# A change to a kernel

A Trainium2 kernel in raw Bass. Each change is traced through the code before it is run; then its result is given, and at the end why.

## The inputs

From the reference program:

~~~python
D_MODEL = 2048
BATCH = 1
SEQ = 256
DEPTH = 1
DEC_BATCH = 8
DEC_SEQ = 1
PAST_LEN = 2048
PAGE_SIZE = 128
D_CONV = D_MODEL // 2
CONV_W = 3
N_HEADS = 8
DK = D_MODEL // 32
DV = 2 * DK
QK_W = N_HEADS * 2 * DK
V_W = N_HEADS * DV
ROT_DIM = DK // 4
ROPE_THETA = 500000.0
N_MEM = 256
MEM_HEADS = 4
MEM_HD = D_MODEL // 8
CROSS_W = MEM_HEADS * MEM_HD
N_BRANCH = 3
N_KEYS = 128
N_EXPERTS = N_KEYS * N_KEYS
PEER_HEADS = 8
PEER_TOPK = 16
D_KEY = 256
Q_BLOCK = 128
PEER_BLOCK = 128
EPS = 1e-6
NEG_INF = -1e30
IN_WIDTHS = (D_CONV, D_CONV, D_CONV, QK_W, QK_W, V_W, CROSS_W, N_BRANCH * D_MODEL)
IN_COLS = sum(IN_WIDTHS)
SPLIT_POINTS = tuple(int(s) for s in np.cumsum(IN_WIDTHS)[:-1])
kernel_name = "hybrid_conv_diffattn_mem_peer_step"
~~~

The reference program's inputs, by name, type and shape:

~~~text
x_prompt: float32 [1, 256, 2048]
x_sample: float32 [8, 1, 2048]
mem_prompt: float32 [1, 256, 2048]
cache_k: float32 [1, 160, 128, 8, 128]
cache_v: float32 [1, 160, 128, 8, 128]
page_table: int32 [8, 16]
state_conv: float32 [1, 8, 2, 1024]
cache_mem_k: float32 [1, 8, 256, 4, 256]
cache_mem_v: float32 [1, 8, 256, 4, 256]
norm1_w: float32 [1, 2048]
w_in: float32 [1, 2048, 13312]
conv_w: float32 [1, 3, 1024]
q_norm_w: float32 [1, 64]
k_norm_w: float32 [1, 64]
lambda_q1: float32 [1, 64]
lambda_k1: float32 [1, 64]
lambda_q2: float32 [1, 64]
lambda_k2: float32 [1, 64]
subln_w: float32 [1, 128]
mem_norm_w: float32 [1, 2048]
w_mem_kv: float32 [1, 2048, 2048]
mq_norm_w: float32 [1, 256]
mk_norm_w: float32 [1, 256]
w_conv_out: float32 [1, 1024, 2048]
w_diff_out: float32 [1, 1024, 2048]
w_cross_out: float32 [1, 1024, 2048]
w_o: float32 [1, 2048, 2048]
norm2_w: float32 [1, 2048]
w_peer_q: float32 [1, 2048, 2048]
sub_keys: float32 [1, 2, 128, 128]
peer_u: float32 [1, 16384, 2048]
peer_v: float32 [1, 16384, 2048]
~~~

## The kernel

This version passes the check below. Parts that the changes do not touch are left out, as marked.

~~~python
from contextlib import ExitStack, contextmanager
import numpy as np
import concourse.bass as bass
from concourse import mybir
F32 = mybir.dt.float32
I32 = mybir.dt.int32
U32 = mybir.dt.uint32
ALU = mybir.AluOpType
ACT = mybir.ActivationFunctionType
X = mybir.AxisListType.X
ds = bass.ds
P = 128
D = 2048
KC = D // P
TP, TS = 256, 8
NT = TP + TS
DC = D // 2
BC = DC // P
HEADS, DK, DV = 8, 64, 128
MH, MD, NM = 4, 256, 256
PAGES, PAGE = 16, 128
# ... lines 22 to 28 left out
TILES = [(0, P), (P, P), (TP, TS)]
class Steps:
    def __init__(self, eng, sem):
        self.eng, self.sem, self.base, self.k = eng, sem, 0, 0
    def run(self, ins):
        ins.then_inc(self.sem, 1)
        self.k += 1
    def settle(self):
        self.eng.wait_ge(self.sem, self.base + self.k)
    def reach(self, k):
        self.eng.wait_ge(self.sem, self.base + k)
# ... lines 40 to 43 left out
    def loop(self, n, per):
        base, k = self.base, self.k
        with self.eng.Fori(0, n) as i:
            self.base, self.k = base + (i * per + k), 0
            yield i
            assert self.k == per, f"the body has {self.k} steps, not {per}"
        self.base, self.k = base, k + n * per
def build(nc, A, O):
# ... lines 52 to 66 left out
    with ctx:
# ... lines 68 to 71 left out
        ps = ctx.enter_context(nc.psum_tensor("ps", [P, 8, 512], F32))
        wring = sb("wring", [P, NR, KC, BLK])
        bregion = sb("bregion", [P, 4096])
        ring4 = sb("ring4", [P, 4, DC])
# ... lines 76 to 79 left out
        S = sb("S", [P, TS, PAGES, 2 * HEADS])
# ... lines 81 to 91 left out
        x_rows, h2_rows = rows[:, :, 0:D], rows[:, :, D:2 * D]
# ... lines 93 to 100 left out
        colrows, lam4 = work[0:72, 0:P], work[:, P:P + 4 * DK].rearrange("p (a n) -> p a n", a=4)
# ... lines 102 to 141 left out
        ident = sb("ident", [P, P])
        ones = sb("ones", [P, P])
        cols = sb("cols", [P, 72])
        stT = sb("stT", [P, BC, 2 * TS])
# ... lines 146 to 149 left out
        zst = sb("zst", [P, 2, NT])
        stat = sb("stat", [P, 64])
        pt = sb("pt", [1, TS * PAGES], I32)
        Sm = sb("Sm", [P, TS, 2, MH])
        small = sb("small", [P, 5, P])
        head_rows, halves, half_rows = stat[:, 48:48 + HEADS], stat[:, 56:58], stat[:, 32:40]
# ... lines 156 to 162 stand in the diff
            exp_in exp_out sum_in sum_full a_ready tt_full qk_T s_full sm_ready exp_ready
            p_ready at_full at_ready o_full attn_done vpage_used vo_ready sub_in sub_full sub_scaled
            gate_full gate_done y_full y_taken merge_ready x_again h2_ready h2T_full h2T_taken
            sk_in sk_full sk_ready gate_in gate_out idx_ready sT_full sT_in u_used a_in a_out w_ready
# ... lines 167 to 173 stand in the diff
        k_landed = [sem(f"k_landed{i}") for i in range(8)]
        v_landed = [sem(f"v_landed{i}") for i in range(11)]
        qb_landed = [sem(f"qb_landed{i}") for i in range(2)]
        u_landed = [sem(f"u_landed{i}") for i in range(4)]
# ... lines 178 to 200 left out
        selfA = small[:, 4, 64:128].rearrange("p (h b) -> p h b", h=HEADS)
        def first_unit(a):
            return 2 * a + 2
        ATTN = MH + HEADS
        AREA = ps[:, 3:6, :].rearrange("p a b -> p (a b)")
# ... lines 206 to 217 stand in the diff
                for r in range(NR):
                    if before:
                        sp.wait_ge(s[before[0]], before[1] - 2 * (NR - 1 - r))
                    fetch(r, src, col + r * BLK)
                with sp.Fori(0, n // NR - 1) as i:
                    for r in range(NR):
                        sp.wait_ge(s["chunk_full"], i * (2 * NR) + (c0 + 2 * r + 2))
# ... lines 225 to 228 left out
            def gate_weights(b, n, r, i=0):
                sp.wait_ge(s["y_full"], i * (2 * NR) + (16 * b + 2 * n - 2))
                fetch(r, w_in, i * (NR * BLK) + (gate_col[b] + n * BLK))
            def branch_weights(b, n, r, i=0):
                sp.dma_start(bwring[:, r], w_br[b][:, :, ds(i * (NR * BLK) + n * BLK, BLK)]).then_inc(bw_landed[r], 16)
            for b in range(3):
                if b == 0:
                    sp.wait_ge(s["chunk_full"], C_O - 2)
                    fetch(0, w_in, gate_col[b])
                    sp.wait_ge(s["chunk_full"], C_O)
# ... lines 239 to 245 left out
                with sp.Fori(0, 8 // NR - 1) as i:
# ... lines 247 to 251 left out
            sp.wait_ge(s["y_ready"], 1)
            sp.dma_start(O["y_prompt"][0, 0:P, :], x_rows[:, 0, :]).then_inc(s["y_stored"], 16)
            sp.wait_ge(s["y_ready"], 2)
            sp.dma_start(O["y_sample"].rearrange("b t d -> (b t) d"), x_rows[0:TS, 2, :]).then_inc(s["y_stored"], 16)
            for q in range(4):
                sp.wait_ge(s["y_part"], q + 1)
                sp.dma_start(O["y_prompt"][0, P:2 * P, q * 512:(q + 1) * 512], x_rows[:, 1, q * 512:(q + 1) * 512]).then_inc(s["y_stored"], 16)
            sp.wait_ge(s["y_stored"], 96)
        @block.gpsimd
        def _(pool):
            st = Steps(pool, s["pool_done"])
            pool.sem_inc(s["kpage_used"], 8)
# ... lines 264 to 269 stand in the diff
            for dst, name in ((qn_w, "q_norm_w"), (kn_w, "k_norm_w"), (mq_w, "mq_norm_w"), (mk_w, "mk_norm_w")):
                pool.dma_start(dst[:, :], A[name][0:1, :].to_broadcast([P, dst.shape[1]])).then_inc(s["small_in"], 16)
            pool.dma_start(sub_w[:, :], A["subln_w"].rearrange("a p -> p a")).then_inc(s["small_in"], 16)
            for j, name in enumerate(("lambda_q1", "lambda_k1", "lambda_q2", "lambda_k2")):
# ... lines 274 to 284 stand in the diff
            pool.wait_ge(s["pt_in"], 16)
            pool.wait_ge(s["st_full"], 1)
            pool.wait_ge(s["small_in"], 80)
# ... lines 288 to 298 left out
            def multiply_pages(i, g):
                par, half = g // 4, g % 2
                pool.wait_ge(qb_landed[par], i * 16 + 16)
                for r in (1, 3):
                    pool.wait_ge(k_landed[4 * half + r], i * 64 + 16 * (g // 2 + 1))
                    st(nc.gpsimd.tensor_tensor(kpages[4 * half + r], kpages[4 * half + r], qb[:, par, :], ALU.mult))
                    pool.sem_inc(s["kprod_ready"], 1)
            load_pages(0, 0)
            with st.loop(TS // 2 - 1, 16) as i:
# ... lines 308 to 317 left out
            with pool.Fori(0, TS // 2) as i:
                for par in range(2):
# ... lines 320 to 322 left out
                    for t in range(2):
                        pool.wait_ge(s["kpage_used"], i * 4 + (TS * PAGES + 4 + 2 * par + t + 1))
                        pool.dma_start(ring4[:, 2 * par + t, :], cmem_k[ds(b * NM + t * P, P), :]).then_inc(k_landed[2 * par + t], 16)
# ... lines 326 to 334 left out
            pool.dma_start(O["conv_sample"][0, :, 0, :], A["state_conv"][0, :, 1, :]).then_inc(s["conv_stored"], 16)
# ... lines 336 to 363 left out
            for t in range(2):
                st(nc.gpsimd.affine_select(out=mask[:, t, :], in_=mask[:, t, :], compare_op=ALU.is_ge, fill=NEG,
                                           base=t * P, pattern=[[-1, TP]], channel_multiplier=1))
            pool.sem_inc(s["consts"], 1)
# ... lines 368 to 374 left out
            pool.dma_start(x_rows[:, 0:2, :], A["x_prompt"][0].rearrange("(t p) d -> p t d", p=P)).then_inc(s["x_again"], 16)
            pool.wait_ge(s["vpage_used"], VPAGES)
            pool.dma_start(x_rows[0:TS, 2, :], A["x_sample"].rearrange("b t d -> (b t) d")).then_inc(s["x_again"], 16)
            st(nc.gpsimd.iota(iota_i, pattern=[[1, TOPK]], base=0, channel_multiplier=0))
            pool.sem_inc(s["consts"], 1)
# ... lines 380 to 382 left out
            pool.dma_start(n2_w, A["norm2_w"][0:1, :].to_broadcast([P, D])).then_inc(s["n2_in"], 16)
            pool.dma_start(sk_rows, A["sub_keys"][0].rearrange("c k d -> k c d")).then_inc(s["sk_in"], 16)
            def gather(table, dst, idx, landed):
                pool.sem_inc(s["gather_turn"], 1)
# ... lines 387 to 428 left out
                pool.wait_ge(s["u_used"], U_SLOTS + j // 2 + 1)
                gather(peer_v, u_slots[(U_SLOTS + j // 2) % UR], picks(2 * PH - 1, j + 1), u_landed[(U_SLOTS + j // 2) % UR])
            pool.wait_ge(s["qk_stored"], 64)
# ... lines 432 to 459 stand in the diff
                    last = mm(ps[:, (2 * r + c) % 4, 0:NT], wring[:, r, k, c * P:(c + 1) * P], rhs[:, k, :], start=(k == 0), stop=(k == KC - 1))
                last.then_inc(s["chunk_full"], 1)
            def linear(g0, n_blocks, c0, rhs, turn=None):
# ... lines 463 to 472 left out
            def turner(c0, m0):
                def turn(q, m):
                    pe.wait_ge(s["chunk_taken"], m + (c0 + 4 + 1))
                    pe.wait_ge(s["rows_taken"], m + (m0 + 1))
                    for t, (first, n) in enumerate(TILES):
                        last = nc.tensor.transpose(ps[0:n, 4 + q % 2, t * P:(t + 1) * P], zst[:, q % 2, first:first + n], ident[:, :])
# ... lines 479 to 485 stand in the diff
                    pe.wait_ge(s["xT_taken"], BC + k - 3)
                transpose_rows(h2_rows, k, 4 + k % 4, TILES[0:2]).then_inc(s["xT_full"], 1)
            pe.wait_ge(s["xT_taken"], BC + KC)
            linear(G_QKV + 4, 12, C_QKV + 8, hT, turner(C_QKV + 8, R_QKV + 8))
            linear(G_CONV, 12, C_CONV, hT)
            def conv_state():
                pe.wait_ge(s["conv_ready"], 1)
                pe.wait_ge(s["rows_taken"], 32 + 2)
                for j in range(BC):
                    last = nc.tensor.transpose(ps[0:2 + TS, 6 + j // 4, (j % 4) * P:(j % 4 + 1) * P], conv[:, BC + j, TP - 2:NT], ident[:, :])
                last.then_inc(s["cs_full"], 1)
            def own_scores():
                pe.wait_ge(s["self_in"], 1)
                mm(ps[:, 3, 0:P], ones[0:TS, :], small[0:TS, 0, :], start=True, stop=True).then_inc(s["self_full"], 1)
            def turn_maxima(m, n):
                pe.wait_ge(s["max_full"], m + 1)
                nc.tensor.transpose(ps[0:n, 6, 0:P], small[:, 1, 0:n], ident[:, :]).then_inc(s["max_diag"], 1)
            def spread_maxima(m, n):
                pe.wait_ge(s["mb_full"], m + 1)
                mm(ps[:, 6, P:P + n], ones[0:n, :], small[0:n, 2, 0:n], start=True, stop=True).then_inc(s["max_diag"], 1)
            def sum_partitions(m, n):
                pe.wait_ge(s["sum_in"], m + 1)
                mm(ps[:, 7, P:P + n], ones[:, :], small[:, 1, 0:n], start=True, stop=True).then_inc(s["sum_full"], 1)
# ... lines 509 to 577 left out
            def outputs_of(a):
                pe.wait_ge(s["at_ready"], a + 1)
                v, col, n = (mkv, DC + a * MD, 2) if a < MH else (rows, 2 * DC + (a - MH) * DV, 1)
                for f in range(n):
                    for k in range(2):
                        last = mm(AREA[:, 512 + f * 256:512 + (f + 1) * 256], v[:, k, col + f * P:col + (f + 1) * P],
                                  temp[:, 1536 + k * 256:1536 + (k + 1) * 256], start=(k == 0), stop=(k == 1))
                last.then_inc(s["o_full"], 1)
            def own_values(q):
                pe.wait_ge(s["gate_done"], q + 2)
                for h in range(HEADS):
                    last = mm(ps[:, (q + 1) % 2, NT + h * TS:NT + (h + 1) * TS], rows[0:TS, 2, 2 * DC + h * DV:2 * DC + (h + 1) * DV],
                              selfA[0:TS, h, :], start=True, stop=True)
                last.then_inc(s["own_values_done"], 1)
            def value_round(n):
# ... lines 593 to 595 left out
                elif n < MEM_ROUNDS:
                    pe.wait_ge(s["sums_masked"], n)
                elif n % 4 == 0:
                    pe.wait_ge(s["sums_masked"], MEM_ROUNDS + (n - MEM_ROUNDS) // 4)
                for p in pages:
                    pe.wait_ge(v_landed[page_slot(p)], 16 * (page_use(p) + 1))
                for q in range(2):
                    for p in pages:
                        g = p % 4
                        if p < MEM_PAGES:
                            w, first, final = Sm[:, p // 2, p % 2, :], True, True
                        else:
                            d = p - MEM_PAGES
                            w, first, final = Ad[:, d // PAGES, d % PAGES, :], n % 4 == 0, n % 4 == 3
                        last = mm(ps[g * QUAD:g * QUAD + w.shape[1], 6 + q, :], w, v_slots[page_slot(p)][:, q * 512:(q + 1) * 512], start=first, stop=final)
                        if q == 1:
# ... lines 612 to 618 stand in the diff
                last.then_inc(s["columns_done"], 1)
            def sub_sums(h0):
                pe.wait_ge(s["sub_in"], 1)
                for h in range(h0, h0 + 4):
                    if h >= 4:
                        pe.wait_ge(s["sub_taken"], h - 3)
                    mm(ps[:, 4 + h % 4, 0:NT], ones[:, :], sq_mkv[:, h * NT:(h + 1) * NT], start=True, stop=True).then_inc(s["sub_full"], 1)
# ... lines 626 to 640 stand in the diff
                a = (q - 2) // 2
                if 0 <= a < ATTN:
                    if (q % 2, k) == (0, 0):
                        turn_in(a)
# ... lines 645 to 662 left out
            for q in range(32):
# ... lines 664 to 668 left out
                if q == 7:
                    pe.wait_ge(s["columns_kept"], 1)
                if 9 <= q < 13:
                    pe.wait_ge(s["columns_kept"], q - 7)
                if 14 <= q < 30 and q % 2 == 0:
                    pe.wait_ge(s["columns_kept"], 1 + MEM_ROUNDS + (q - 12) // 2)
# ... lines 675 to 686 left out
            for k in range(KC):
                if k >= 4:
                    pe.wait_ge(s["h2T_taken"], k - 3)
                transpose_rows(x_rows, k, 4 + k % 4, TILES).then_inc(s["h2T_full"], 1)
# ... lines 691 to 731 left out
            for v in range(PH * TOPK):
                if v == TURN:
                    pe.wait_ge(s["sT_in"], 1)
                    nc.tensor.transpose(ps[:, 4, 0:TS], own_idx_f[0:TS, :], ident[0:TS, 0:TS])
                    nc.tensor.transpose(ps[:, 4, TS:2 * TS], gates[0:TS, 2, :], ident[0:TS, 0:TS]).then_inc(s["sT_full"], 1)
# ... lines 737 to 741 left out
            for b in range(TS):
                v = own_v_slot(b)
                pe.wait_ge(e_landed[v % ER], 16 * (v // ER + 1))
                for q in range(4):
                    last = mm(ps[0:TS, 4 + q, :], wz[:, b, :], e_slots[v % ER][:, q * 512:(q + 1) * 512], start=(b == 0), stop=(b == TS - 1))
# ... lines 747 to 752 left out
        def _(act):
            st = Steps(act, s["act_done"])
            A_ = nc.scalar.activation
            act.sem_inc(s["chunk_taken"], 4)
            act.sem_inc(s["gate_done"], 2)
            junk = cflat[:, 0:D]
            def square_sums(tiles):
                for col, src, n in tiles:
                    st(A_(junk[0:n], src, ACT.Square, accum_out=stat[0:n, col:col + 1]))
            def root(n, ap):
                act.wait_ge(s["sqrt_in"], n)
# ... lines 764 to 773 stand in the diff
                st(A_(hT[:, k, :], ps[:, k % 8, 0:NT], ACT.Copy, scale=cols[:, k:k + 1]))
                act.sem_inc(s["xT_taken"], 1)
            act.wait_ge(s["mem_in"], 16)
            square_sums([(3 + t, h2_rows[:, t, :], P) for t in range(2)])
            act.sem_inc(s["x_ss"], 1)
            root(2, stat[:, 3:5])
            act.wait_ge(s["lam_pre"], 1)
            st(A_(lam[:, 0:2], lam[:, 0:2], ACT.Exp))
            act.sem_inc(s["lam_exp"], 1)
            def to_stage(n_chunks, c0, m0):
                with st.loop(n_chunks // 4, 4) as i:
                    for q in range(4):
                        act.wait_ge(s["chunk_full"], i * 4 + (c0 + q + 1))
                        act.wait_ge(s["rows_taken"], i * 4 + (m0 + q + 1))
                        st(A_(zst[:, q % 2, :], ps[:, q, 0:NT], ACT.Copy))
                        act.sem_inc(s["chunk_taken"], 1)
            def to_rows(n_chunks, c0, m0, out, col):
                act.wait_ge(s["rows_taken"], m0 + 2)
                with st.loop(n_chunks // 4, 12) as i:
                    for q in range(4):
                        act.wait_ge(s["chunk_full"], i * 4 + (c0 + q + 1))
                        st(A_(zst[:, q % 2, :], ps[:, q, 0:NT], ACT.Copy))
                        act.sem_inc(s["chunk_taken"], 1)
                        act.wait_ge(s["tr_full"], i * 4 + (m0 + q + 1))
                        at = ds(i * (4 * P) + (col + q * P), P)
                        st.run(A_(out[:, 0:2, at], ps[:, 4 + q % 2, 0:2 * P].rearrange("p (t n) -> p t n", t=2), ACT.Copy))
                        st(A_(out[0:TS, 2, at], ps[0:TS, 4 + q % 2, 2 * P:3 * P], ACT.Copy))
                        act.sem_inc(s["rows_taken"], 1)
            to_stage(8, C_QKV, R_QKV)
            for k in range(KC, 2 * KC):
                if k == KC + 8:
                    root(3, small[:, 3, 0:48])
                act.wait_ge(s["xT_full"], k + 1)
                st(A_(memT[:, k - KC, :], ps[:, 4 + k % 4, 0:NM], ACT.Copy, scale=cols[:, k:k + 1]))
                act.sem_inc(s["xT_taken"], 1)
            to_rows(24, C_QKV + 8, R_QKV + 8, rows, DC)
            def conv_chunks(i0, n):
                with st.loop(n, 4) as i:
                    for q in range(4):
                        act.wait_ge(s["chunk_full"], i * 4 + (C_CONV + 4 * i0 + q + 1))
                        st(A_(cflat[:, ds(i * (4 * NT) + (4 * i0 + q) * NT, NT)], ps[:, q, 0:NT], ACT.Copy))
                        act.sem_inc(s["chunk_taken"], 1)
            conv_chunks(0, 6)
            act.wait_ge(s["token_done"], 2 + TS)
            def memory_chunk(i, q):
                act.wait_ge(s["chunk_full"], i * 4 + (C_MEM + q + 1))
                st(A_(mkv[:, q % 2, ds(i * (2 * BLK) + (q // 2) * BLK, BLK)], ps[:, q % 4, 0:BLK], ACT.Copy))
                act.sem_inc(s["chunk_taken"], 1)
# ... lines 822 to 829 left out
            def sigmoid(q):
# ... lines 831 to 833 left out
                act.sem_inc(s["gate_done"], 1)
            def keep_turned(a):
# ... lines 836 to 838 left out
                act.sem_inc(s["qk_T"], 1)
            def exponentials(a):
                u = a % 2
                act.wait_ge(s["sm_ready"], a + 1)
                for n in range(2 if a < MH else 4):
                    if a < MH:
                        dst, src, scale = temp[:, 1024 + n * 256:1024 + (n + 1) * 256], AREA[:, 1024 + n * 256:1024 + (n + 1) * 256], MD ** -0.5
                    else:
                        dst, scale = temp[:, 512 + n * 256:512 + (n + 1) * 256], DK ** -0.5
# ... lines 848 to 851 left out
                act.sem_inc(s["exp_ready"], 1)
            def keep_weights(a):
                act.wait_ge(s["at_full"], a + 1)
                st(A_(temp[:, 1536:2048], AREA[:, 0:512], ACT.Copy))
                act.sem_inc(s["at_ready"], 1)
            def keep_output(a):
# ... lines 858 to 863 left out
                act.sem_inc(s["o_taken"], 1)
            def sample_exponentials():
# ... lines 866 to 868 left out
                act.sem_inc(s["exp_out"], 1)
            def memory_exponentials():
                act.wait_ge(s["exp_in"], 2)
                st(A_(Sm_f, Sm_f, ACT.Exp, scale=MD ** -0.5))
                act.sem_inc(s["exp_out"], 1)
# ... lines 874 to 892 left out
            act.sem_inc(s["attn_done"], 1)
            def gates_of(first, n):
                with st.loop(n // 4, 4) as i:
                    for q in range(4):
                        act.wait_ge(s["gate_full"], i * 4 + (first + q + 1))
                        act.wait_ge(s["y_taken"], i * 4 + (first + q + 1))
                        st(A_(zst[:, q % 2, :], ps[:, q % 2, 0:NT], ACT.Sigmoid))
                        act.sem_inc(s["gate_done"], 1)
            gates_of(32, 16)
            to_stage(16, C_O, R_O)
            for k in range(KC):
                act.wait_ge(s["h2T_full"], k + 1)
                st(A_(hT[:, k, :], ps[:, 4 + k % 4, 0:NT], ACT.Copy, scale=cols[:, 56 + k:57 + k]))
                act.sem_inc(s["h2T_taken"], 1)
            act.wait_ge(s["x1_rows"], 1)
            square_sums([(t, x_rows[0:n, t, :], n) for t, (_, n) in enumerate(TILES)])
            act.sem_inc(s["n2_ss"], 1)
# ... lines 910 to 912 left out
            def activations(g):
                act.wait_ge(s["a_in"], g + 1)
                st(A_(act_g[:, g % 4, :], act_a[:, g % 4, :], ACT.Gelu))
                act.sem_inc(s["a_out"], 1)
            def winners(g):
# ... lines 918 to 920 left out
                act.sem_inc(s["gate_out"], 1)
            def own_winners():
                act.wait_ge(s["own_gate_in"], 1)
                st(A_(win_v[:, 2, :], own_shifted, ACT.Exp, scale=stat[:, 2:3]))
                act.sem_inc(s["own_gate_out"], 1)
            def own_activations():
                act.wait_ge(s["own_a_in"], 1)
                st(A_(own_g, own_a, ACT.Gelu))
                act.sem_inc(s["own_a_out"], 1)
            def diagonal(v):
# ... lines 931 to 939 left out
                act.sem_inc(s["diag_ready"], 1)
            def diagonals(first, last):
                for v in range(first, last):
# ... lines 943 to 960 left out
        def _(dve):
            st = Steps(dve, s["dve_done"])
            V = nc.vector
            TT, TSC, STT, CP, RED, REC = V.tensor_tensor, V.tensor_scalar, V.scalar_tensor_tensor, V.tensor_copy, V.tensor_reduce, V.reciprocal
            def signal(name, n=1):
                dve.sem_inc(s[name], n)
            def root(n):
                signal("sqrt_in")
                dve.wait_ge(s["sqrt_out"], n)
            signal("rows_taken", 2)
# ... lines 971 to 979 stand in the diff
            st.settle()
            def row_factors(n, ap):
                dve.wait_ge(s["x_ss"], n)
                st(TSC(ap, ap, 1.0 / D, EPS, ALU.mult, ALU.add))
# ... lines 984 to 1003 stand in the diff
            st(RED(lam[:, 0:1], lam4[:, 0, :], X, ALU.add))
            st(RED(lam[:, 1:2], lam4[:, 2, :], X, ALU.add))
            signal("lam_pre")
            row_factors(2, stat[:, 3:5])
            for t in range(2):
                st.run(TSC(h2_rows[:, t, :], h2_rows[:, t, :], stat[:, 3 + t:4 + t], None, ALU.mult))
            st.settle()
            signal("x_scaled")
            dve.wait_ge(s["lam_exp"], 1)
            st(TT(lam[:, 2:3], lam[:, 1:2], lam[:, 0:1], ALU.subtract))
            st(TSC(lam[:, 3:4], lam[:, 2:3], LAM_INIT, None, ALU.subtract))
            dve.wait_ge(s["xT_full"], KC)
            st(V.memset(rows[:, 2, :], 0.0))
            def rows_from(n_chunks, m0, out, add=False):
                with st.loop(n_chunks // 4, 8) as i:
                    for q in range(4):
# ... lines 1020 to 1026 left out
                        else:
                            st.run(CP(out[:, 0:2, at], src))
                            st(CP(out[0:TS, 2, at], own))
                        signal("rows_taken")
            rows_from(8, R_QKV, rows)
            dve.wait_ge(s["small_in"], 80)
            dve.wait_ge(s["rope_in"], 16)
# ... lines 1034 to 1110 left out
            for step in steps:
                for j in range(BC):
                    st.run(step(j))
                st.settle()
            st(TT(conv[:, 0:BC, :], conv[:, 0:BC, :], conv[:, 2 * BC:3 * BC, :], ALU.mult))
            signal("conv_ready")
            b0, b1, b2, b3, b4 = [small[:, n, :] for n in range(5)]
            st(TT(prod[0:TS], rows[0:TS, 2, 0:DC], rows[0:TS, 2, DC:2 * DC], ALU.mult))
            st(RED(b4[0:TS, 0:16], prod[0:TS].rearrange("p (g w) -> p g w", w=DK), X, ALU.add))
            st(TT(b0[0:TS].rearrange("p (b c) -> p b c", b=TS), b4[0:TS, 0:16].unsqueeze(1).broadcast_to([TS, TS, 16]),
                  ident[0:TS, 0:TS].unsqueeze(2).broadcast_to([TS, TS, 16]), ALU.mult))
# ... lines 1122 to 1124 left out
            st(RED(c3(b1), by_page, X, ALU.max))
            def memory_key_norm():
                dve.wait_ge(s["chunk_taken"], C_MEM + 8 + 4)
                sqm = cflat[:, 2 * BC * NT:2 * BC * NT + D].rearrange("p (t n) -> p t n", t=2)
                mk = mkv[:, :, 0:DC]
                st(TT(sqm, mk, mk, ALU.mult))
                st(RED(b3[:, 0:8], cflat[:, 2 * BC * NT:2 * BC * NT + D].rearrange("p (g w) -> p g w", w=MD), X, ALU.add))
                st(TSC(b3[:, 0:8], b3[:, 0:8], 1.0 / MD, EPS, ALU.mult, ALU.add))
                root(5)
                st(REC(b3[:, 0:8], b3[:, 0:8]))
                mk4 = mk.rearrange("p t (g w) -> p t g w", w=MD)
                st(TT(mk4, mk4, b3[:, 0:8].rearrange("p (t g) -> p t g", t=2).unsqueeze(3).broadcast_to([P, 2, 4, MD]), ALU.mult))
                for t in range(2):
                    st.run(TT(mk4[:, t], mk4[:, t], mk_w[:, :].unsqueeze(1).broadcast_to([P, 4, MD]), ALU.mult))
# ... lines 1139 to 1145 stand in the diff
                        dve.wait_ge(k_landed[2 * par + t], i * 16 + (16 * 16 + 16))
                        st(TT(prods[t], ring4[:, 2 * par + t, :], qb[:, par, :], ALU.mult))
# ... lines 1148 to 1153 stand in the diff
            def turned_maxima(m, n):
                dve.wait_ge(s["max_diag"], 2 * m + 1)
                st(RED(stat[0:n, 40:41], ps[0:n, 6, 0:P], X, ALU.max))
                st(TSC(b2[0:n, 0:n], ident[0:n, 0:n], stat[0:n, 40:41], None, ALU.mult))
                signal("mb_full")
            def spread_maxima(m, n):
                dve.wait_ge(s["max_diag"], 2 * m + 2)
                st(CP(b3[:, 0:n], ps[:, 6, P:P + n]))
            over_pages = lambda ap: c3(ap).unsqueeze(2).broadcast_to([P, TS, PAGES, 16])
# ... lines 1163 to 1173 stand in the diff
                st(TT(b0, b0, b3, ALU.subtract))
                signal("exp_in")
            def page_sums():
                dve.wait_ge(s["exp_out"], 1)
                st(RED(c3(b1), by_page, X, ALU.add))
                signal("sum_in")
            def probabilities():
                dve.wait_ge(s["sum_full"], 1)
                st(TT(b1, ps[:, 7, P:2 * P], b0, ALU.add))
                st(REC(b1, b1))
                odd = b1.rearrange("p (a c) -> p a c", c=2)[:, :, 1:2]
                st(TSC(odd, odd, lam[:, 3:4], None, ALU.mult))
                st.run(TT(S[:, :, :, :], S[:, :, :, :], over_pages(b1), ALU.mult))
                st(TT(b0, b0, b1, ALU.mult))
                ob = b0.rearrange("p (a c) -> p a c", c=2)
                st(TT(b4[:, 0:64].unsqueeze(2), ob[:, :, 0:1], ob[:, :, 1:2], ALU.add))
                st(TT(selfA[0:TS], b4[0:TS, 0:64].rearrange("p (b h) -> p h b", b=TS),
                      ident[0:TS, 0:TS].unsqueeze(1).broadcast_to([TS, HEADS, TS]), ALU.mult))
                st(TT(m3, mem3[:, :, 0, :], mem3[:, :, 1, :], ALU.max))
                signal("max_full")
# ... lines 1194 to 1221 left out
            def maxima_of(a):
                u = a % 2
                dve.wait_ge(s["s_full"], a + 1)
                if a < MH:
                    n, scale = 2, MD ** -0.5
                    st(RED(stat[:, 16 * u:16 * u + n], AREA[:, 1024:1536].rearrange("p (a n) -> p a n", a=2), X, ALU.max))
                else:
                    n, scale = 4, DK ** -0.5
# ... lines 1230 to 1233 left out
                st(TSC(stat[:, 16 * u + 4:16 * u + 4 + n], stat[:, 16 * u:16 * u + n], -scale, None, ALU.mult))
                signal("sm_ready")
            def normalise(a):
                u = a % 2
                dve.wait_ge(s["exp_ready"], a + 1)
                if a < MH:
                    st(REC(stat[:, 16 * u + 12:16 * u + 14], stat[:, 16 * u + 8:16 * u + 10]))
                    for t in range(2):
                        part = temp[:, 1024 + t * 256:1024 + (t + 1) * 256]
                        st.run(TSC(part, part, stat[:, 16 * u + 12 + t:16 * u + 13 + t], None, ALU.mult))
                    st.settle()
                else:
                    r4 = stat[:, 16 * u + 12:16 * u + 16]
                    st(REC(r4, stat[:, 16 * u + 8:16 * u + 12]))
                    st(TSC(r4[:, 1:4:2], r4[:, 1:4:2], lam[:, 3:4], None, ALU.mult))
                    parts = [temp[:, 512 + n * 256:512 + (n + 1) * 256] for n in range(4)]
                    for t in range(2):
                        st.run(TSC(parts[2 * t], parts[2 * t], r4[:, 2 * t:2 * t + 1], None, ALU.mult))
# ... lines 1252 to 1256 left out
            def mask_sums(m):
                heads = MH if m < MEM_ROUNDS else HEADS
                dve.wait_ge(s["vpage_used"], 4 * (m + 1) if m < MEM_ROUNDS else MEM_PAGES + PAGES * (m - MEM_ROUNDS + 1))
                if m:
                    dve.wait_ge(s["columns_done"], m)
# ... lines 1262 to 1269 stand in the diff
                st(CP(oT_diff[:, :, TP:NT], ps[:, (q + 1) % 2, NT:NT + 64].rearrange("p (h b) -> p h b", b=TS)))
                signal("columns_kept")
            def keep_columns(q, m):
                dve.wait_ge(s["columns_done"], m + 1)
                if m < MEM_ROUNDS:
                    for f in range(2):
                        st.run(CP(oT_mem[:, f:BC:2, TP + 2 * m:TP + 2 * m + 2], ps[:, (q + 1) % 2, NT + 8 * f:NT + 8 * f + 8].rearrange("p (b h) -> p h b", b=2)))
                    st.settle()
                else:
                    own = oT_diff[:, :, TP + m - MEM_ROUNDS:TP + m - MEM_ROUNDS + 1]
                    st(TT(own, own, ps[:, (q + 1) % 2, NT:NT + BC].unsqueeze(2), ALU.add))
                signal("columns_kept")
            def subln_squares():
                dve.wait_ge(s["o_taken"], ATTN)
                st(TT(sq_mkv[:, 0:BC * NT], of, of, ALU.mult))
                signal("sub_in")
            def subln_means(h0):
                for h in range(h0, h0 + 4):
                    dve.wait_ge(s["sub_full"], h + 1)
                    st(TSC(sq_mkv[:, h * NT:(h + 1) * NT], ps[:, 4 + h % 4, 0:NT], 1.0 / DV, EPS, ALU.mult, ALU.add))
                    signal("sub_taken")
            def subln_factors(h0):
                part = sq_mkv[:, h0 * NT:(h0 + 4) * NT]
                st(REC(part, part))
            st.run(TT(head_rows, ident[:, 0:HEADS], ident[:, QUAD:QUAD + HEADS], ALU.add))
            st.run(V.memset(halves, 0.0))
            st.run(TSC(sub_w[:, :], sub_w[:, :], 1.0 - LAM_INIT, None, ALU.mult))
            st.settle()
            st.run(TT(head_rows, head_rows, ident[:, 2 * QUAD:2 * QUAD + HEADS], ALU.add))
            st.run(V.memset(halves[0:64, 0:1], 1.0))
            st.run(V.memset(halves[64:P, 1:2], 1.0))
            st.settle()
            st(TT(head_rows, head_rows, ident[:, 3 * QUAD:3 * QUAD + HEADS], ALU.add))
# ... lines 1303 to 1309 stand in the diff
            exponents()
            maxima_of(0)
            page_sums()
# ... lines 1313 to 1324 left out
            for q in range(6, 32):
# ... lines 1326 to 1330 left out
                if a < ATTN and q % 2 == 0:
                    if a == MH:
                        dve.wait_ge(s["consts"], 2)
# ... lines 1334 to 1389 left out
            dve.wait_ge(s["consts"], 3)
# ... lines 1391 to 1541 left out
def kernel(**inputs):
# ... lines 1543 to 1545 left out
    arrays, A, O = {}, {}, {}
    for name, a in list(inputs.items()) + [("rope_tab", rope_table())]:
        a = np.ascontiguousarray(a)
        arrays[f"in_{name}_dram"] = a
        A[name] = nc.dram_tensor(f"in_{name}_dram", a.shape, mybir.dt.from_np(a.dtype), kind="ExternalInput").ap()
    for name, shape in _OUTS:
        O[name] = nc.dram_tensor(f"out_{name}_dram", shape, F32, kind="ExternalOutput").ap()
# ... lines 1553 to 1555 left out
~~~

## The check

Each version is built for the chip and then run in the instruction-level simulator with its race detector on. The run must end, and the outputs must be finite and agree with the reference within bounds. A version can fail by a data race, a semaphore race, a deadlock, NaN or inf, wrong values, a read of memory that it has not written, or a refusal by the build. The simulator fills memory that was never written with NaN and refuses most reads of bytes that still belong to an earlier tile.

## Change 1, to the kernel above

~~~diff
--- before.py
+++ after.py
@@ -156,7 +156,7 @@
         own_sum = mq_w[:, :]
         mask = small[:, 0:4, :].rearrange("p a b -> p (a b)").rearrange("p (t n) -> p t n", t=2)
         Sm_f = Sm[:, :, :, :].rearrange("p a b c -> p (a b c)")
-        names = """consts x_in x_clear xT_taken2 mem_in cols_in st_in small_in lam_in rope_in pt_in x_ss x_scaled xT_full xT_taken
+        names = """consts x_in x_in1 x_in2 x_ss2 x_clear xT_taken2 mem_in cols_in st_in small_in lam_in rope_in pt_in x_ss x_scaled xT_full xT_taken
             cols_full cols_ready st_full chunk_full chunk_taken tr_full rows_taken kprod_ready
             scores_clear q_ready qk_stored q_scratch kpage_used token_done conv_ready cs_full cs_rows
             conv_stored sqrt_in sqrt_out mk_ready mkv_stored self_full self_in max_full max_diag mb_full
@@ -167,7 +167,7 @@
             own_idx_ready own_gate_in own_gate_out own_a_in own_a_out own_w_ready spread_full spread_used y_part
             diag_ready v_used yo_full y_ready y_stored zero_ready dve_done act_done pool_done
             n2_in lam_pre lam_exp x1_rows n2_ss o_taken own_values_done
-            sums_masked columns_done columns_kept sub_taken gather_turn loop_turn""".split()
+            sums_masked sums_added columns_done columns_kept sub_taken gather_turn loop_turn""".split()
         s = {n: sem(n) for n in names}
         w_landed = [sem(f"w_landed{i}") for i in range(NR)]
         bw_landed = [sem(f"bw_landed{i}") for i in range(NR)]
@@ -206,12 +206,13 @@
         block = ctx.enter_context(nc.Block())
         @block.sync
         def _(sp):
+            sp.dma_start(x_rows[:, 0, :], A["x_prompt"][0, 0:P, :]).then_inc(s["x_in"], 16)
+            sp.dma_start(x_rows[:, 1, :], A["x_prompt"][0, P:2 * P, :]).then_inc(s["x_in1"], 16)
+            sp.dma_start(x_rows[0:TS, 2, :], A["x_sample"].rearrange("b t d -> (b t) d")).then_inc(s["x_in2"], 16)
             sp.dma_start(colrows[0:16, :], A["norm1_w"][0].rearrange("(k p) -> k p", p=P)).then_inc(s["cols_in"], 16)
             sp.dma_start(colrows[16:32, :], A["mem_norm_w"][0].rearrange("(k p) -> k p", p=P)).then_inc(s["cols_in"], 16)
             sp.dma_start(colrows[32:56, :], A["conv_w"][0].rearrange("w (k p) -> (w k) p", p=P)).then_inc(s["cols_in"], 16)
             sp.dma_start(colrows[56:72, :], A["norm2_w"][0].rearrange("(k p) -> k p", p=P)).then_inc(s["cols_in"], 16)
-            sp.dma_start(x_rows[:, 0:2, :], A["x_prompt"][0].rearrange("(t p) d -> p t d", p=P)).then_inc(s["x_in"], 16)
-            sp.dma_start(x_rows[0:TS, 2, :], A["x_sample"].rearrange("b t d -> (b t) d")).then_inc(s["x_in"], 16)
             def fetch(r, src, col):
                 sp.dma_start(wring[:, r], src[:, :, ds(col, BLK)]).then_inc(w_landed[r], 16)
             def stream(n, src, col, c0, before):
@@ -264,6 +265,13 @@
             pool.sem_inc(s["u_used"], UR)
             pool.sem_inc(s["v_used"], ER)
             pool.sem_inc(s["token_done"], 2)
+            st(nc.gpsimd.memset(ident[:, :], 0.0))
+            st(nc.gpsimd.affine_select(out=ident[:, :], in_=ident[:, :], compare_op=ALU.not_equal, fill=1.0, base=0,
+                                       pattern=[[-1, P]], channel_multiplier=1))
+            st(nc.gpsimd.memset(ones[:, :], 1.0))
+            pool.sem_inc(s["consts"], 1)
+            pool.wait_ge(s["x_in"], 16)
+            pool.wait_ge(s["x_in1"], 16)
             pool.dma_start(pt[:, :], A["page_table"].rearrange("(a b) n -> a (b n)", a=1)).then_inc(s["pt_in"], 16)
             st_rows = ring4[0:2 * TS, 0, :]
             pool.dma_start(st_rows, A["state_conv"][0].rearrange("b t c -> (b t) c")).then_inc(s["st_in"], 16)
@@ -274,11 +282,6 @@
                 pool.dma_start(lam4[:, j, :], A[name][0:1, :].to_broadcast([P, DK])).then_inc(s["lam_in"], 16)
             pool.dma_start(h2_rows[:, 0:2, :], A["mem_prompt"][0].rearrange("(t p) d -> p t d", p=P)).then_inc(s["mem_in"], 16)
             pool.dma_start(rope[:, :, :], rope_tab).then_inc(s["rope_in"], 16)
-            st(nc.gpsimd.memset(ident[:, :], 0.0))
-            st(nc.gpsimd.affine_select(out=ident[:, :], in_=ident[:, :], compare_op=ALU.not_equal, fill=1.0, base=0,
-                                       pattern=[[-1, P]], channel_multiplier=1))
-            st(nc.gpsimd.memset(ones[:, :], 1.0))
-            pool.sem_inc(s["consts"], 1)
             pool.wait_ge(s["q_ready"], 1)
             pool.dma_start(q_dram, rows[0:TS, 2, 0:DC]).then_inc(s["q_scratch"], 16)
             pool.wait_ge(s["q_scratch"], 16)
@@ -432,28 +435,32 @@
         @block.tensor
         def _(pe):
             mm = nc.tensor.matmul
+            def warm(n):
+                for _ in range(n):
+                    mm(ps[:, 5, :], ident[:, :], ones[:, :].unsqueeze(1).broadcast_to([P, 4, P]), start=True, stop=True)
             pe.wait_ge(s["consts"], 1)
+            warm(9)
             pe.wait_ge(s["cols_in"], 64)
-            nc.tensor.transpose(ps[:, 0, 0:72], colrows, ident[0:72, 0:72]).then_inc(s["cols_full"], 1)
-            pe.wait_ge(s["st_in"], 16)
-            for j in range(BC):
-                last = nc.tensor.transpose(ps[:, 1, j * 16:(j + 1) * 16], ring4[0:16, 0, j * P:(j + 1) * P], ident[0:16, 0:16])
-            last.then_inc(s["st_full"], 1)
+            nc.tensor.transpose(ps[:, 7, 0:72], colrows, ident[0:72, 0:72]).then_inc(s["cols_full"], 1)
+            warm(4)
             def transpose_rows(src, k, bank, tiles):
                 for t, (first, n) in enumerate(tiles):
                     last = nc.tensor.transpose(ps[:, bank, first:first + n], src[0:n, t, k * P:(k + 1) * P], ident[0:n, 0:n])
                 return last
-            pe.wait_ge(s["x_scaled"], 1)
+            pe.wait_ge(s["x_scaled"], 2)
             for k in range(KC):
-                if k < 2:
+                if k == 7:
                     pe.wait_ge(s["cols_ready"], 1)
                 if k >= 8:
                     pe.wait_ge(s[("xT_taken", "xT_taken2")[k % 2]], (k - 8) // 2 + 1)
-                for t, (first, n) in enumerate(TILES):
-                    last = mm(ps[:, k % 8, first:first + n], x_rows[0:n, t, k * P:(k + 1) * P], small[0:n, t, 0:n], start=True, stop=True)
-                last.then_inc(s["xT_full"], 1)
+                transpose_rows(x_rows, k, k % 8, TILES[0:2])
+                mm(ps[:, k % 8, TP:NT], x_rows[0:TS, 2, k * P:(k + 1) * P], small[0:TS, 2, 0:TS], start=True, stop=True).then_inc(s["xT_full"], 1)
             pe.wait_ge(s["xT_taken"], BC)
             pe.wait_ge(s["xT_taken2"], BC)
+            pe.wait_ge(s["st_in"], 16)
+            for j in range(BC):
+                last = nc.tensor.transpose(ps[:, 6, j * 16:(j + 1) * 16], ring4[0:16, 0, j * P:(j + 1) * P], ident[0:16, 0:16])
+            last.then_inc(s["st_full"], 1)
             def chunk(r, c, n, rhs):
                 pe.wait_ge(s["chunk_taken"], n + 1)
                 for k in range(KC):
@@ -479,7 +486,7 @@
                     last.then_inc(s["tr_full"], 1)
                 return turn
             linear(G_QKV, 4, C_QKV, hT, turner(C_QKV, R_QKV))
-            pe.wait_ge(s["x_scaled"], 2)
+            pe.wait_ge(s["x_scaled"], 3)
             pe.wait_ge(s["rows_taken"], 2 + 8)
             for k in range(KC):
                 if k >= 4:
@@ -612,7 +619,7 @@
                             last.then_inc(s["vpage_used"], 1)
             def columns(q, m):
                 pe.wait_ge(s["gate_done"], q + 2)
-                pe.wait_ge(s["sums_masked"], m + 1)
+                pe.wait_ge(s["sums_added"], m + 1)
                 pick, parts = (half_rows, 2) if m < MEM_ROUNDS else (head_rows, 1)
                 for f in range(parts):
                     last = mm(ps[:, (q + 1) % 2, NT + 8 * f:NT + 8 * f + 8], own_sum[:, f * P:(f + 1) * P], pick, start=True, stop=True)
@@ -626,15 +633,15 @@
             def aside(q, k):
                 if (q, k) == (1, 23):
                     turn_maxima(0, nk)
-                if (q, k) == (2, 7):
+                if (q, k) == (2, 11):
                     spread_maxima(0, nk)
-                if (q, k) == (3, 4):
+                if (q, k) == (3, 8):
                     sum_partitions(0, nk)
-                if (q, k) == (4, 2):
+                if (q, k) == (4, 4):
                     turn_maxima(1, nm)
-                if (q, k) == (4, 15):
+                if (q, k) == (4, 17):
                     spread_maxima(1, nm)
-                if (q, k) == (5, 15):
+                if (q, k) == (5, 17):
                     sum_partitions(1, nm)
                 if (q, k) == (6, 4):
                     own_values(q)
@@ -764,10 +771,15 @@
                 st(A_(ap, ap, ACT.Sqrt))
                 act.sem_inc(s["sqrt_out"], 1)
             act.wait_ge(s["x_clear"], 1)
-            act.wait_ge(s["x_in"], 32)
+            st(A_(stat[:, 60:61], stat[:, 60:61], ACT.Square))
+            act.wait_ge(s["x_in"], 16)
             square_sums([(0, x_rows[:, 0, :], P)])
             act.sem_inc(s["x_ss"], 1)
+            st(A_(stat[:, 61:62], stat[:, 61:62], ACT.Sqrt))
             root(1, stat[:, 0:3])
+            act.wait_ge(s["x_ss2"], 1)
+            st(A_(x_rows[:, 1, :], x_rows[:, 1, :], ACT.Copy, scale=stat[:, 1:2]))
+            act.sem_inc(s["x_scaled"], 1)
             act.wait_ge(s["cols_ready"], 1)
             for k in range(0, KC, 2):
                 act.wait_ge(s["xT_full"], k + 1)
@@ -971,9 +983,9 @@
             signal("y_taken", 2)
             st(V.memset(stat[:, :], 1.0))
             signal("x_clear")
-            dve.wait_ge(s["x_in"], 32)
             squares = cflat[:, D:2 * D]
             for t in (1, 2):
+                dve.wait_ge(s[("x_in1", "x_in2")[t - 1]], 16)
                 n = TILES[t][1]
                 st.run(V.tensor_tensor_reduce(out=squares[0:n] if t == 1 else cflat[0:n, 2 * D:3 * D], in0=x_rows[0:n, t, :], in1=x_rows[0:n, t, :], scale=1.0, scalar=0.0,
                                               op0=ALU.mult, op1=ALU.add, accum_out=stat[0:n, t:t + 1]))
@@ -984,20 +996,21 @@
                 root(n)
                 st(REC(ap, ap))
             row_factors(1, stat[:, 0:3])
+            signal("x_ss2")
             dve.wait_ge(s["consts"], 1)
-            for t, (_, n) in enumerate(TILES):
-                st.run(TSC(small[0:n, t, 0:n], ident[0:n, 0:n], stat[0:n, t:t + 1], None, ALU.mult))
+            st.run(TSC(x_rows[:, 0, :], x_rows[:, 0, :], stat[:, 0:1], None, ALU.mult))
+            st.run(TSC(small[0:TS, 2, 0:TS], ident[0:TS, 0:TS], stat[0:TS, 2:3], None, ALU.mult))
             st.settle()
             signal("x_scaled")
             dve.wait_ge(s["cols_full"], 1)
-            st.run(CP(cols[:, :], ps[:, 0, 0:72]))
-            dve.wait_ge(s["st_full"], 1)
-            st(CP(stT[:, :, :], ps[:, 1, 0:P].rearrange("p (a b) -> p a b", a=BC)))
+            st(CP(cols[:, :], ps[:, 7, 0:72]))
             signal("cols_ready")
             for k in range(1, KC, 2):
                 dve.wait_ge(s["xT_full"], k + 1)
                 st(TSC(hT[:, k, :], ps[:, k % 8, 0:NT], cols[:, k:k + 1], None, ALU.mult))
                 signal("xT_taken2")
+            dve.wait_ge(s["st_full"], 1)
+            st(CP(stT[:, :, :], ps[:, 6, 0:P].rearrange("p (a b) -> p a b", a=BC)))
             dve.wait_ge(s["lam_in"], 64)
             st(TT(lam4[:, 0, :], lam4[:, 0, :], lam4[:, 1, :], ALU.mult))
             st(TT(lam4[:, 2, :], lam4[:, 2, :], lam4[:, 3, :], ALU.mult))
@@ -1139,7 +1152,12 @@
                 st.settle()
                 signal("mk_ready")
             memory_key_norm()
-            with st.loop(TS // 2, 8) as i:
+            def own_maxima():
+                dve.wait_ge(s["self_full"], 1)
+                st(CP(b0, ps[:, 3, 0:P]))
+                st(TT(b1, b1, b0, ALU.max))
+                signal("max_full")
+            def score_memory(i):
                 for par in range(2):
                     dve.wait_ge(qb_landed[par], i * 16 + (64 + 16))
                     for t in range(2):
@@ -1148,6 +1166,10 @@
                         signal("kpage_used")
                         st(RED(Sm_f[:, ds(i * 16 + (par * 8 + t * 4), 4)], prods[t].rearrange("p (g w) -> p g w", w=MD), X, ALU.add))
                     signal("token_done")
+            with st.loop(TS // 2 - 1, 8) as i:
+                score_memory(i)
+            own_maxima()
+            score_memory(TS // 2 - 1)
             dve.wait_ge(s["cs_full"], 1)
             st(CP(cs_rows[0:2 + TS, :].rearrange("p (a b) -> p a b", a=2), ps[0:2 + TS, 6:8, :]))
             signal("cs_rows")
@@ -1163,11 +1185,6 @@
             mem3, n_m = Sm[:, :, :, :], TS * MH
             m3 = b1[:, 0:n_m].rearrange("p (b h) -> p b h", b=TS)
             over_m = lambda ap: ap[:, 0:n_m].rearrange("p (b h) -> p b h", b=TS).unsqueeze(2).broadcast_to([P, TS, 2, MH])
-            def own_maxima():
-                dve.wait_ge(s["self_full"], 1)
-                st(CP(b0, ps[:, 3, 0:P]))
-                st(TT(b1, b1, b0, ALU.max))
-                signal("max_full")
             def exponents():
                 spread_maxima(0, P)
                 st.run(TT(S[:, :, :, :], S[:, :, :, :], over_pages(b3), ALU.subtract))
@@ -1262,8 +1279,9 @@
                 as_heads = lambda ap: ap.rearrange("p (h c) -> p h c", h=heads)
                 st(TT(as_heads(own_heads), as_heads(ps[:, 6:8, :].rearrange("p a b -> p (a b)")),
                       head_rows[:, 0:heads].unsqueeze(2).broadcast_to([P, heads, DC // heads]), ALU.mult))
+                signal("sums_masked")
                 st(RED(own_sum[:, 0:DC // heads], own_heads.rearrange("p (h c) -> p c h", h=heads), X, ALU.add))
-                signal("sums_masked")
+                signal("sums_added")
             of = oflat[:, BC * NT:2 * BC * NT]
             def keep_own(q):
                 dve.wait_ge(s["own_values_done"], 1)
@@ -1303,7 +1321,6 @@
             for f in range(2):
                 st.run(TSC(half_rows[:, MH * f:MH * f + MH], head_rows[:, 0:MH], halves[:, f:f + 1], None, ALU.mult))
             st.settle()
-            own_maxima()
             first_merge(0)
             turned_maxima(0, P)
             first_merge(1)
~~~

### Trace

**Step 1. The hunks in order.**
- Names: adds `x_in1 x_in2 x_ss2` and `sums_added`.
- sync: three x loads go first, each on its own semaphore.
- pool: ident, ones and the first `consts` move to the front; waits on `x_in` and `x_in1` are added before its DMAs.
- PE head: `warm` writes bank 5; colrows go to bank 7; the state transpose goes to bank 6 after the xT loop; x tiles 0 and 1 become plain transposes.
- PE: the memory-row wait becomes `x_scaled` 3.
- PE `columns`: waits on `sums_added`.
- PE `aside`: five of its points move later.
- ACT head: two table-warming ops on stat columns 60 and 61; `x_rows[:, 1]` is scaled in place.
- DVE head: split x waits, in-place scale of `x_rows[:, 0]`, `cols` from bank 7, `stT` from bank 6.
- DVE: the memory scoring loop is peeled to 3 + 1, with `own_maxima()` between (bank 3, `b0`, `b1`, `max_full`); the old call is removed.
- DVE `mask_sums`: two signals.

**Step 2. Are all x bytes landed and unshared before the in-place scaling?** DVE waits `("x_in1", "x_in2")[t - 1]` at 16 for t = 1, 2; ACT waits `x_in` 16. DVE scales tile 0 after `row_factors(1, ...)`, which waits `x_ss` 1, raised after ACT's squares of tile 0. ACT scales tile 1 after `x_ss2`, which DVE raises after its own squares settle and after the reciprocal. Both reads precede the overwrites. The raw x is needed later, but pool reloads it under `x_again`.

**Step 3. `x_scaled` counts.** Increments: ACT (tile 1), DVE (tile 0 and the small diagonal), DVE again (memory rows). Could DVE's second stand in for ACT's? It follows `row_factors(2, ...)`, needing `x_ss` 2, which ACT raises after its own `x_scaled`. So 2 means both tiles, and 3 means the memory rows. Tile 2 is multiplied by `small[0:TS, 2, 0:TS]`, written before DVE's signal. The values agree with the old product.

**Step 4. Banks 5, 6, 7 at the head.** `warm` reads ident and ones after `consts` 1; its output is 512 fp32, one bank, and the rhs is 4 × 128 = 512 columns, a legal read. The next bank 5 write is k = 5 on the same engine; the Trainium skill's TensorE page says matmuls complete in program order. Bank 7: DVE copies columns 0:72, settles, raises `cols_ready`; PE waits for it at k == 7, the first xT write there. k = 0 to 6 use banks 0 to 6; k = 8 and 9 wait for 1 taken on each side, k = 15 for 4. Bank 6 takes the state after both `xT_taken` and `xT_taken2` reach 8, so the xT banks are read out. Its next printed write is the memory transpose at k = 2, behind `x_scaled` 3, which DVE raises after the `stT` copy. Closed.

**Step 5. Pool and ACT heads.** Pool's three compute steps move ahead of DMAs only, so its step count at later points is unchanged. `st_full` still gates the ring4 reuse. ACT's ops on columns 60 and 61 follow `x_clear`, so they read 1.0; DVE's accumulators are columns 1 and 2.

**Step 6. `sums_masked` and `sums_added`.** The first follows the settled multiply that reads `ps[:, 6:8, :]`; value rounds need just that. The second follows the reduce into `own_sum`, which `columns` reads. Before the next multiply DVE waits `columns_done` m. The split holds.

**Step 7. The peeled loop.** Each body has 2 × 2 × (TT, RED) = 8 steps; `st.loop(3, 8)` covers i = 0, 1, 2, then i = 3 runs with plain integers: `qb_landed` 128, `k_landed` 320, Sm columns 48 to 63. `own_maxima` uses `b0`, `b1`, bound above, and `b1` holds page maxima from `st(RED(c3(b1), by_page, X, ALU.max))`. The scoring writes `Sm_f` and `prods`; its printed lines do not touch `b1`. The call site of `own_scores` is left out, so whether `self_full` could depend on the last token cannot be decided; nothing printed says it does.

**Step 8. What did the old place of `max_full` order?** Old DVE order: scoring, `dve.wait_ge(s["cs_full"], 1)`, the copy of `ps[0:2 + TS, 6:8, :]` into `cs_rows`, and, much later, `own_maxima()` with `signal("max_full")`. New order: scoring i = 0..2, `max_full` = 1, scoring i = 3, wait `cs_full`, copy of banks 6 and 7.

PE side: `conv_state` writes transposes into `ps[0:2 + TS, 6 + j // 4, ...]`, partitions 0 to 9 of banks 6 and 7. It must precede (1, 23), since in the old code `max_full` came only after `cs_full`. At (1, 23) `turn_maxima(0, nk)` does `pe.wait_ge(s["max_full"], m + 1)` with m = 0, then `nc.tensor.transpose(ps[0:n, 6, 0:P], ...)`. That overwrites bank 6, columns 0 to 127, partitions 0 to 9 included.

With `max_full` at 1 before DVE's fourth memory pass, that wait no longer implies the copy happened.

**Step 9. Does anything else hold PE at (1, 23) until the copy?** The copy's own signal is `cs_rows`; no printed PE line waits on it. Back-pressure at q = 0 and 1: `gate_done` starts at 2 (`act.sem_inc(s["gate_done"], 2)`) and `y_taken` at 2 (`signal("y_taken", 2)`), so the first two rounds need no DVE merge by those counters. `mk_ready` and `token_done` are raised before the copy, so a wait on either would not cover it. Weight fetches on sync for the first gate wait on `chunk_full`; the branch fetch conditions and PE's loop head are left out. In the printed lines, PE's write of bank 6 and DVE's read of it have no order.

The consequence is a write against a read in one bank and quadrant, which the Trainium skill's PSUM page calls a collision that hardware does not arbitrate, or a copy that takes transposed maxima into the conv state rows.

**Step 10. The rest of the moved call.** Bank 3 is read earlier, which only widens the gap to the later AREA writes. The later `aside` points still precede their consumers: DVE runs `first_merge(1)` then `exponents()`, and the (2, 11) spread follows q = 1. No cycle shows.

**Step 11. Weighing.** The head rewrite and the signal split hold on each point traced. The fault is the early `max_full`, which drops the only printed edge between the conv-state copy of banks 6 and 7 and the maxima transpose into bank 6. A hidden wait on sync or PE might restore it. The forecast is a data race on PSUM bank 6, ahead of any wrong value in the conv state output.

Verdict before the run: it fails with a data race (chance of passing: 32 in 100).

### Result

The version failed with a data race.

~~~text
PsumBankConflict: PSUM bank conflict (core 0): DVE READ(ps) and the earlier PE WRITE(ps) both use PSUM bank 6, partitions 0-31, and nothing orders them: the earlier instruction is PE instruction #1408 and engine DVE is only synchronized with PE instructions through #1359.
Prior Instruction I-7517 :  PE Matmult wait:S[max_full]>=1 out=[dt.float32@ps_set+3072:[[4096, 128], [1, 128]]] in=[dt.float32@sb_ident_set:[[128, 128], [1, 128]], dt.float32@sb_small_set+128:[[640, 128], [1, 128]]] start_tensor_calc=True stop_tensor_calc=True is_transpose=True tile_size=(128, 128) tile_position=(0, 0)  update:S[max_diag]++1
Current Instruction I-14339 : DVE TensorCopy wait:S[cs_full]>=1 out=[dt.float32@sb_Ad_set:[[1024, 10], [1, 1024]]] in=[dt.float32@ps_set+3072:[[4096, 10], [1, 1024]]]  update:S[dve_done]++1
~~~

## Trying a fix

Steps 8 and 9 found this. PE #1408, the `max_full` transpose of `turn_maxima(0, nk)`, writes bank 6 before DVE's `cs_full` copy, which knows PE only through #1359. The repair must make PE wait for the settled copy; a `cs_rows` wait at (1, 23) keeps the peeled scoring and early `own_maxima()`.

~~~diff
--- before.py
+++ after.py
@@ -633,4 +633,5 @@
             def aside(q, k):
                 if (q, k) == (1, 23):
+                    pe.wait_ge(s["cs_rows"], 1)
                     turn_maxima(0, nk)
                 if (q, k) == (2, 11):
~~~

DVE raises `cs_rows` after the copy of banks 6 and 7, so the transpose and every later PE write there follow the read. Between `max_full` and `cs_rows` DVE needs only the last scoring pass and `cs_full`, which the old order also needed before this point, so no cycle appears. The remaining risk is another order that the late `max_full` gave to left-out lines, or a left-out use of `cs_rows`; both look unlikely. Chance of passing: 87 in 100.

The patched version passed the check.

The run confirms that the `cs_rows` wait orders the bank 6 transpose after DVE's copy, with no deadlock; the patched version was not run on a chip. The patch cures the fault. It gives up part of the early `max_full`: PE at (1, 23) now also waits for `score_memory(TS // 2 - 1)`, which precedes the copy. Moving the `cs_full` wait and the copy ahead of `own_maxima()` on DVE is another place to mend; moving them only ahead of the last scoring pass would still leave `max_full` before the copy.

## Why change 1 failed

The deciding rule is on the Trainium skill's PSUM page: two engines on one bank and quadrant need an order. Before the change `own_maxima()` stood after the copy on DVE, so `max_full` also meant that banks 6 and 7 had been read. A chip could be harmed too (not run): where the two accesses overlap in time, that page has such a collision raise an error and corrupt reads. A transpose finishing first also leaves maxima where conv state is copied.

The trace in hindsight. Steps 8 and 9 decided it, and both hold: the first saw what `max_full` had stood for, and the second that no printed PE line waits on `cs_rows`, the wait that the patch adds.

Step 9 rested on left-out loop-head and branch-fetch conditions; the result settles that nothing there orders the pair. Step 7 left open where `own_scores` is called; the patched version keeps `own_maxima()` before the last scoring pass and ends, so that wait makes no deadlock.

To carry over. When a signal is moved earlier on its engine, list the reads and writes that it used to follow. Check whether an engine that waits on it then uses the same PSUM bank and quadrant, or the same bytes elsewhere where one of the two is a write, with nothing else to order them.
